# A change to a kernel

A Trainium2 kernel in Tile for eight cores. Each change is traced through the code before it is run; then its result is given, and at the end why.

## The inputs

From the reference program:

~~~python
D_MODEL = 2048
BATCH = 1
SEQ = 256
DEPTH = 2
HEAD_DIM = 128
ROPE_THETA = 10000.0
NORM_EPS = 1e-6
A_HEADS = 8
A_WIDTH = A_HEADS * HEAD_DIM
DIL_CONFIGS = ((128, 1), (512, 4), (2048, 16))
B_HEADS = 4
B_VDIM = 2 * HEAD_DIM
B_WIDTH = B_HEADS * B_VDIM
Q_BLOCK = 128
C_HEADS = D_MODEL // HEAD_DIM
C_WIDTH = C_HEADS * HEAD_DIM
MOBA_BLOCK = 256
MOBA_TOPK = 3
MOBA_Q_CHUNK = 16
AB_IN = 3 * A_WIDTH + 3 * B_WIDTH + (A_WIDTH + B_WIDTH)
C_IN = 4 * C_WIDTH
N_AB = (DEPTH + 1) // 2
N_C = DEPTH // 2
kernel_name = "hybrid_dilated_diff_moba_gated"
_drawn_inputs = setup_float32
def setup_float32(seed: int = 0) -> dict:
    key = jax.random.key(0)
    ks = jax.random.split(key, 10)
    f32 = jnp.float32
    x = jax.random.normal(ks[0], (BATCH, SEQ, D_MODEL), f32)
    norm_ab = 1.0 + 0.02 * jax.random.normal(ks[1], (N_AB, D_MODEL), f32)
    w_in_ab = jax.random.normal(ks[2], (N_AB, D_MODEL, AB_IN), f32) * D_MODEL ** -0.5
    w_out_ab = jax.random.normal(ks[3], (N_AB, A_WIDTH + B_WIDTH, D_MODEL), f32) * (A_WIDTH + B_WIDTH) ** -0.5
    lam_ab = 0.1 * jax.random.normal(ks[4], (N_AB, 4, HEAD_DIM), f32)
    subln_ab = 1.0 + 0.02 * jax.random.normal(ks[5], (N_AB, B_VDIM), f32)
    norm_c = 1.0 + 0.02 * jax.random.normal(ks[6], (N_C, D_MODEL), f32)
    w_in_c = jax.random.normal(ks[7], (N_C, D_MODEL, C_IN), f32) * D_MODEL ** -0.5
    w_out_c = jax.random.normal(ks[8], (N_C, C_WIDTH, D_MODEL), f32) * C_WIDTH ** -0.5
    final_norm = 1.0 + 0.02 * jax.random.normal(ks[9], (D_MODEL,), f32)
    return {"x": x, "norm_ab": norm_ab, "w_in_ab": w_in_ab, "w_out_ab": w_out_ab,
            "lam_ab": lam_ab, "subln_ab": subln_ab, "norm_c": norm_c, "w_in_c": w_in_c,
            "w_out_c": w_out_c, "final_norm": final_norm}
def setup_float32(seed=0):
    import zlib
    import numpy as np
    out = dict(_drawn_inputs(seed))
    spreads = {}
    factors = {'norm_ab': 4.14, 'subln_ab': 8.0, 'norm_c': 8.0, 'final_norm': 2.788}
    for name, (base, spread) in spreads.items():
        noise = np.random.default_rng([zlib.crc32(name.encode()), seed]).standard_normal(out[name].shape)
        drawn = base * np.exp(spread * noise) if base else spread * noise
        out[name] = __import__('jax').numpy.asarray(drawn.astype(out[name].dtype))
    for name, factor in factors.items():
        out[name] = (out[name] * factor).astype(out[name].dtype)
    return out
def setup_inputs():
    return {k: jnp.asarray(v).astype(jnp.bfloat16) for k, v in setup_float32(0).items()}
~~~

## The kernel

This version passes the check below.

~~~python
import math
import numpy as np
import concourse.bass as bass
from concourse import mybir
BF = mybir.dt.bfloat16
F32 = mybir.dt.float32
H = mybir.dt.float16
ALU = mybir.AluOpType
ACTF = mybir.ActivationFunctionType
AX = mybir.AxisListType
NEG = -1.0e30
def input_shard_spec():
    return {}
def _tables():
    i = np.arange(128)[:, None]
    j = np.arange(128)[None, :]
    diag_rel = i - j
    off_rel = 128 + i - j
    def mult(rel):
        n = ((rel >= 0) & (rel <= 128)).astype(np.float64)
        n += (rel >= 0) & (rel % 4 == 0)
        n += (rel >= 0) & (rel % 16 == 0)
        return n
    with np.errstate(divide="ignore"):
        a_off, a_diag = (np.where(mult(r) > 0, np.log(mult(r)), NEG) for r in (off_rel, diag_rel))
    causal = np.where(diag_rel >= 0, 0.0, NEG)
    off = np.stack([a_off, np.zeros((128, 128))])
    diag = np.stack([a_diag, causal])
    mask = np.concatenate([off, diag], 2).astype(np.float32)
    inv = 1.0 / (10000.0 ** (np.arange(0, 128, 2, dtype=np.float64) / 128))
    ang = np.arange(256, dtype=np.float64)[None, :] * inv[:, None]
    s = 128.0 ** -0.25
    com = np.concatenate([np.cos(ang) * s, np.sin(ang) * s], 1).astype(np.float32)
    sc = np.zeros((2, 128, 8), np.float32)
    sc[0, :, 0] = 1.0
    sc[1, :, 1] = -1.0
    sc[0, :, 6] = 0.5
    sc[1, :, 2] = 0.5 * (1.0 - (0.8 - 0.6 * math.exp(0.0)))
    sc[1, :, 3] = 1.0 / 256
    sc[0, :, 4] = 1.0
    sc[1, :, 4] = 1e-6
    sc[1, :, 5] = 1.0
    return mask, com, sc
def kernel(tc, ins, outs):
    nc = tc.nc
    x = ins["x"]
    out = outs[0]
    w_ab, wo_ab, w_c, wo_c = ins["w_in_ab"], ins["w_out_ab"], ins["w_in_c"], ins["w_out_c"]
    lam_init = 0.8 - 0.6 * math.exp(0.0)
    mask_np, com_np, sc_np = _tables()
    mask_t = nc.inline_tensor(mask_np, name="t_mask")
    com_t = nc.inline_tensor(com_np, name="t_com")
    sc_t = nc.inline_tensor(sc_np, name="t_sc")
    V, S, T, G = nc.vector, nc.scalar, nc.tensor, nc.gpsimd
    ET = mybir.EngineType
    with tc.sbuf_pool(name="cst", bufs=1) as cst, tc.sbuf_pool(name="wk", bufs=2) as wk, tc.psum_pool(
        name="pm", bufs=5
    ) as pm, tc.psum_pool(name="ps", bufs=3) as ps, tc.manual_schedule(
        engines={ET.PE, ET.Activation, ET.DVE, ET.Pool}
    ):
        def ptile(shape, dt=F32, big=False):
            if big:
                return pm.tile(shape, dt, name="pmt", tag="pm")
            return ps.tile(shape, dt, name="pst", tag="ps")
        v16 = cst.tile([16, 128], BF, name="v16")
        v8 = cst.tile([8, 128], BF, name="v8")
        xt = cst.tile([128, 2, 2048], BF, name="xt")
        wab = [cst.tile([128, 16, 256], BF, name=f"wab{i}") for i in range(4)]
        wcc = [cst.tile([128, 16, 256], BF, name=f"wcc{i}") for i in range(4)]
        woab = cst.tile([128, 16, 256], BF, name="woab")
        wocc = cst.tile([128, 16, 256], BF, name="wocc")
        com = cst.tile([128, 512], F32, name="com")
        mask = cst.tile([128, 512], F32, name="mask")
        sc = cst.tile([128, 8], F32, name="sc")
        xown = cst.tile([128, 2, 256], BF, name="xown")
        gfin = cst.tile([128, 256], BF, name="gfin")
        nc.sync.dma_start(out=v16[:], in_=ins["norm_ab"][0].rearrange("(k p) -> k p", p=128))
        xr = x[0].rearrange("(b p) d -> p b d", p=128)
        def xload(eng, q):
            eng.dma_start(out=xt[:, :, 512 * q : 512 * q + 512], in_=xr[:, :, 512 * q : 512 * q + 512])
        xload(nc.scalar, 0)
        xload(nc.scalar, 1)
        pid = nc.sync.partition_id()
        cls = nc.sync.snap(pid // 4)
        c256 = nc.sync.snap(pid * 256)
        def wload(tile_, src, q, after=None):
            d = nc.sync.dma_start(
                out=tile_[:, 4 * q : 4 * q + 4, :], in_=src.rearrange("(k p) n -> p k n", p=128)[:, 4 * q : 4 * q + 4, :]
            )
            if after is not None:
                tc.add_manual_dep(
                    d.ins,
                    after.ins.name,
                    mybir.DependencyInfo(mybir.DependencyClass.Sync, mybir.DependencyReason.DATA),
                    reason="leave the DMA queue to the exchange",
                )
        offs_ab = [cls * 2048 + c256, cls * 2048 + c256 + 1024, cls * 2048 + c256 + 2048, c256 + 6144]
        srcs_ab = [w_ab[0][:, bass.ds(nc.sync.snap(o), 256)] for o in offs_ab]
        srcs_c = [w_c[0][:, bass.ds(nc.sync.snap(c256 + 2048 * g), 256)] for g in range(4)]
        wload(wab[0], srcs_ab[0], 0)
        xload(nc.sync, 2)
        wload(wab[0], srcs_ab[0], 1)
        xload(nc.sync, 3)
        wload(wab[0], srcs_ab[0], 2)
        wload(wab[0], srcs_ab[0], 3)
        for q in range(4):
            wload(wab[1], srcs_ab[1], q)
            if q == 0:
                nc.sync.dma_start(out=com[0:64], in_=com_t[:, :])
        nc.sync.dma_start(out=sc[:], in_=sc_t[bass.ds(cls, 1)].rearrange("a p n -> (a p) n"))
        nc.sync.dma_start(out=v8[0:2, :], in_=ins["norm_c"][0][bass.ds(c256, 256)].rearrange("(k p) -> k p", p=128))
        nc.sync.dma_start(out=v8[2:4, :], in_=ins["subln_ab"][0].rearrange("(k p) -> k p", p=128))
        nc.sync.dma_start(out=v8[4:8, :], in_=ins["lam_ab"][0])
        nc.sync.dma_start(out=mask[:, 0:256], in_=mask_t[bass.ds(cls, 1)].rearrange("a p n -> (a p) n"))
        for q in range(4):
            wload(wab[2], srcs_ab[2], q)
        for q in range(4):
            wload(wab[3], srcs_ab[3], q)
        nc.sync.dma_start(out=xown[:], in_=x[0][:, bass.ds(c256, 256)].rearrange("(b p) d -> p b d", p=128))
        nc.sync.dma_start(out=gfin[:], in_=ins["final_norm"][bass.ds(c256, 256)].partition_broadcast(128))
        so_ab = wo_ab[0][:, bass.ds(c256, 256)]
        so_c = wo_c[0][:, bass.ds(c256, 256)]
        for q in range(4):
            wload(woab, so_ab, q)
        late = [(wcc[g], srcs_c[g], q) for g in (1, 0, 2, 3) for q in range(4)] + [(wocc, so_c, q) for q in range(4)]
        for _ in range(2):
            wload(*late.pop(0))
        def load_more(n, after):
            for _ in range(n):
                wload(*late.pop(0), after)
        warm = cst.tile([128, 512], BF, name="warm")
        idf = cst.tile([128, 128], F32, name="idf")
        idb = cst.tile([128, 128], BF, name="idb")
        idh = cst.tile([128, 128], H, name="idh")
        onesf = cst.tile([128, 128], F32, name="onesf")
        onesb = cst.tile([128, 1], BF, name="onesb")
        mhalf = cst.tile([128, 2], F32, name="mhalf")
        V.memset(warm[:], 0.0)
        V.memset(mask[:, 256:512], 0.0)
        G.memset(onesf[:], 1.0)
        G.affine_select(idf[:], onesf[:], [[-1, 128]], ALU.is_equal, 0.0, base=0, channel_multiplier=1)
        G.affine_select(mask[:, 384:512], mask[:, 384:512], [[-1, 128]], ALU.is_ge, NEG, base=0, channel_multiplier=1)
        V.memset(onesb[:], 1.0)
        V.memset(mhalf[:], -0.5)
        V.tensor_copy(idb[:], idf[:])
        V.tensor_copy(idh[:], idf[:])
        def keep_warm(n):
            dm = ptile([128, 512])
            for _ in range(n):
                T.matmul(dm[:], lhsT=warm[:, 0:128], rhs=warm[:], start=True, stop=True)
        gab = cst.tile([128, 16], F32, name="gab")
        xg = cst.tile([128, 16, 256], H, name="xg")
        ssx = cst.tile([128, 2, 4], F32, name="ssx")
        def squares(q):
            for b in range(2):
                junk = wk.tile([128, 512], BF, name="junk")
                S.activation(junk[:], xt[:, b, 512 * q : 512 * q + 512], ACTF.Square, accum_out=ssx[:, b, q : q + 1])
        keep_warm(6)
        p0 = ptile([128, 16], BF)
        T.transpose(p0[:], v16[:], idb[0:16, 0:16])
        V.tensor_copy(gab[:], p0[:])
        def x_block(q, h):
            pt = ptile([128, 2, 256], BF)
            for k in range(2):
                for b in range(2):
                    c0 = 512 * q + 256 * h + 128 * k
                    T.transpose(pt[:, k, 128 * b : 128 * b + 128], xt[:, b, c0 : c0 + 128], idb[:])
            for k in range(2):
                kk = 4 * q + 2 * h + k
                V.tensor_scalar(xg[:, kk, :], pt[:, k, :], gab[:, kk : kk + 1], None, ALU.mult)
        pq = ptile([128, 2, 2, 128], big=True)
        def q_mm(ks):
            for k in ks:
                for f in range(2):
                    T.matmul(pq[:, f], lhsT=wab[0][:, k, 128 * f : 128 * f + 128], rhs=xg[:, k, :], start=k == 0 and f == 0, stop=k == 15 and f == 1)
        cosT, sinT = com[:, 0:256], com[:, 256:512]
        tab = [cst.tile([128, 3, 2, 128], F32, name=f"tab{i}") for i in range(2)]
        rcol = [cst.tile([128, 2], F32, name=f"rcol{i}") for i in range(2)]
        def rstd(ss, layer, bs):
            n = len(bs)
            rc = rcol[layer][:, bs[0] : bs[0] + n]
            ms = wk.tile([128, n], F32, name=f"ms{layer}")
            V.tensor_scalar(ms[:], ss, 1.0 / 2048, 1e-6, ALU.mult, ALU.add)
            G.tensor_tensor(rc, ms[:], mhalf[:, 0:n], ALU.pow)
            def diag():
                dg = wk.tile([128, n, 128], F32, name="dgr")
                for i in range(n):
                    V.tensor_scalar(dg[:, i, :], idf[:], rc[:, i : i + 1], None, ALU.mult)
                return dg
            return diag
        def tables(dg, layer, bs):
            n = len(bs)
            pr = ptile([128, n, 128])
            T.matmul(pr[:], lhsT=onesf[:], rhs=dg[:], start=True, stop=True)
            t = tab[layer][:, :, bs[0] : bs[0] + n, :]
            prf = pr[:].rearrange("p n t -> p (n t)")
            tok = slice(128 * bs[0], 128 * (bs[0] + n))
            V.tensor_tensor(t[:, 0].rearrange("p n t -> p (n t)"), prf, cosT[:, tok], ALU.mult)
            V.tensor_tensor(t[:, 1].rearrange("p n t -> p (n t)"), prf, sinT[:, tok], ALU.mult)
            S.copy(t[:, 2].rearrange("p n t -> p (n t)"), prf)
        def rope_mul(psq, cr, sr):
            shape = [128] + list(psq.shape[1:])
            t1 = wk.tile(shape, F32, name=f"t1_{len(shape)}", bufs=2)
            t2 = wk.tile(shape, F32, name=f"t2_{len(shape)}", bufs=2)
            V.tensor_tensor(t1[:], psq, cr, ALU.mult)
            def rest(part=None):
                if part != 1:
                    V.tensor_tensor(t2[0:64], psq[64:128], sr[0:64], ALU.mult)
                if part != 0:
                    V.tensor_tensor(t2[64:128], psq[0:64], sr[64:128], ALU.mult)
            return t1, t2, rest
        def rope(psq, cr, sr, dst, add):
            t1, t2, rest = rope_mul(psq, cr, sr)
            rest()
            add.tensor_tensor(dst, t1[:], t2[:], ALU.add)
        def scores(b, qk):
            nj = 128 * (b + 1)
            sp = ptile([128, 2, nj])
            for s in range(2):
                for jb in range(b + 1):
                    T.matmul(sp[:, s, 128 * jb : 128 * jb + 128], lhsT=qk[b][:, s], rhs=qk[jb][:, 2 + s], start=True, stop=True)
            return sp
        def softmax(b, sp, msk, lam, hook=None):
            nj = 128 * (b + 1)
            neg = wk.tile([128, 2, nj], F32, name=f"neg{b}", bufs=1)
            nm = wk.tile([128, 2], F32, name="nm")
            den = wk.tile([128, 2], F32, name="den")
            pp = wk.tile([128, 2, nj], H, name=f"pp{b}")
            for s in range(2):
                V.tensor_tensor_reduce(
                    neg[:, s], sp[:, s], msk[:, 128 * (1 - b) : 256], -1.0, 3.0e38, ALU.add, ALU.min, nm[:, s : s + 1]
                )
                S.activation(pp[:, s], neg[:, s], ACTF.Exp, bias=nm[:, s : s + 1], scale=-1.0, accum_out=den[:, s : s + 1])
            if hook:
                hook()
            rd = wk.tile([128, 2], F32, name="rd")
            V.reciprocal(rd[:], den[:])
            pn = wk.tile([128, 2, nj], H, name=f"pn{b}")
            V.tensor_scalar(pn[:, 0], pp[:, 0], rd[:, 0:1], None, ALU.mult)
            if lam is not None:
                V.tensor_scalar(pn[:, 1], pp[:, 1], rd[:, 1:2], lam[:], ALU.mult, ALU.mult)
            else:
                V.tensor_scalar(pn[:, 1], pp[:, 1], rd[:, 1:2], None, ALU.mult)
            return pn
        def ptrans(b, pn, cross):
            ptp = ptile([128, 2, b + 1, 128])
            for hh in range(2):
                for jb in range(b + 1):
                    o = ptp[:, hh, jb, :]
                    js = slice(128 * jb, 128 * jb + 128)
                    T.matmul(o, lhsT=pn[:, hh, js], rhs=idh[:], start=True, stop=cross is None)
                    if cross is not None:
                        T.matmul(o, lhsT=pn[:, 1 - hh, js], rhs=cross[:], start=False, stop=True)
            pts = wk.tile([128, 2, b + 1, 128], H, name=f"pts{b}")
            S.copy(pts[:], ptp[:])
            return pts
        def pv(b, pts, vs):
            po = ptile([128, 2, 128])
            for hh in range(2):
                for jb in range(b + 1):
                    T.matmul(
                        po[:, hh, :], lhsT=vs[jb][:, 128 * hh : 128 * hh + 128], rhs=pts[:, hh, jb, :], start=jb == 0, stop=jb == b
                    )
            return po
        def proj(rhs, w, f, n, pt=None):
            pt = pt if pt is not None else ptile([128, n], big=True)[:]
            for k in range(16):
                T.matmul(pt, lhsT=w[:, k, 128 * f : 128 * f + 128], rhs=rhs(k), start=k == 0, stop=k == 15)
            return pt
        def vmm(pvt, lhs, w, ks):
            for k in ks:
                T.matmul(pvt[:], lhsT=lhs(k), rhs=w[:, k, :], start=k == 0, stop=k == 15)
        def vout(pvt, rc, tag):
            vs = cst.tile([128, 256], H, name=f"v{tag}")
            S.activation(vs[:], pvt[:], ACTF.Copy, scale=rc)
            return vs
        def gate_in(pz, rb):
            zs = wk.tile([128, 128], F32, name="zs", bufs=4)
            V.tensor_tensor(zs[:], pz, rb, ALU.mult)
            return zs
        def gate_th(zs):
            th = wk.tile([128, 128], F32, name="th", bufs=4)
            S.activation(th[:], zs[:], ACTF.Tanh, scale=0.5)
            return th
        def gate_out(zs, th, dst):
            V.scalar_tensor_tensor(dst, th[:], 1.0, zs[:], ALU.add, ALU.mult)
        yab_r = [cst.tile([128, 8, 256], H, name=f"yabr{b}") for b in range(2)]
        x1_r = [cst.tile([128, 8, 129], F32, name=f"x1r{b}") for b in range(2)]
        yc0_r = cst.tile([128, 8, 256], H, name="yc0r")
        yc1_r = [cst.tile([128, 8, 128], H, name=f"yc1r{f}") for f in range(2)]
        x20_r = cst.tile([128, 8, 129], F32, name="x20r")
        x21_r = [cst.tile([128, 8, 65], F32, name=f"x21r{f}") for f in range(2)]
        bufs = (*yab_r, *x1_r, yc0_r, *yc1_r, x20_r, *x21_r)
        with tc.collective(replica_groups=[list(range(8))], shared_outs=[t[:] for t in bufs], sems=len(bufs)) as cc:
            nsem = iter(cc.sems)
            def allgather(dst, src):
                sem = next(nsem)
                inc = cc.remote_dma_broadcast_einops(dst[:], src if isinstance(src, bass.AP) else src[:], remote_sem=sem, repeat="R p f -> S p R f")
                cc.wait_inc(sem, inc, acquire=[dst[:]])
            xa = lambda k: xg[:, k, :]
            xb = [lambda k, b=b: xg[:, k, 128 * b : 128 * b + 128] for b in range(2)]
            qka = cst.tile([128, 4, 2, 128], F32, name="qka")
            qk = [qka[:, :, b, :] for b in range(2)]
            def k_mm(pk, b, f, ks):
                for k in ks:
                    T.matmul(pk, lhsT=wab[1][:, k, 128 * f : 128 * f + 128], rhs=xb[b](k), start=k == 0, stop=k == 15)
            def cs(b):
                return [tab[0][:, i, b].unsqueeze(1).to_broadcast([128, 2, 128]) for i in range(2)]
            def q_rope(b):
                rope(pq[:, :, b], *cs(b), qka[:, 0:2, b], G)
            ssc = wk.tile([128, 2], F32, name="ssc")
            def stats(b):
                V.tensor_reduce(ssc[:, b : b + 1], ssx[:, b, :], AX.X, ALU.add)
                return rstd(ssc[:, b : b + 1], 0, [b])
            for q in range(4):
                squares(q)
            S.copy(com[64:128], com[0:64])
            S.activation(com[0:64, 256:512], com[0:64, 256:512], ACTF.Copy, scale=-1.0)
            for i in range(4):
                x_block(i // 2, i % 2)
            q_mm(range(4))
            x_block(2, 0)
            x_block(2, 1)
            q_mm(range(4, 8))
            x_block(3, 0)
            dg0 = stats(0)
            x_block(3, 1)
            dg1 = stats(1)
            q_mm(range(8, 14))
            tables(dg0(), 0, [0])
            q_mm(range(14, 16))
            q_rope(0)
            dgt1 = dg1()
            pk = [ptile([128, 128], big=True) for f in range(2)]
            pk1 = ptile([128, 2, 128], big=True)
            for k in range(12):
                for f in range(2):
                    k_mm(pk[f][:], 0, f, [k])
            k_mm(pk1[:, 0], 1, 0, range(8))
            for f in range(2):
                k_mm(pk[f][:], 0, f, range(12, 16))
            k_mm(pk1[:, 0], 1, 0, range(8, 16))
            kr = [rope_mul(pk[0][:], tab[0][:, 0, 0], tab[0][:, 1, 0])]
            kr[0][2]()
            kr.append(rope_mul(pk[1][:], tab[0][:, 0, 0], tab[0][:, 1, 0]))
            V.tensor_tensor(qka[:, 2, 0], kr[0][0][:], kr[0][1][:], ALU.add)
            kr[1][2]()
            V.tensor_tensor(qka[:, 3, 0], kr[1][0][:], kr[1][1][:], ALU.add)
            vc = cst.tile([128, 8], F32, name="vc")
            lp = wk.tile([128, 2], F32, name="lp")
            le = wk.tile([128, 2], F32, name="le")
            lamA = cst.tile([128, 1], F32, name="lamA")
            gsub = cst.tile([128, 2], F32, name="gsub")
            beta = cst.tile([128, 1], BF, name="beta")
            dx = cst.tile([128, 128], H, name="dx")
            p1 = ptile([128, 8], BF)
            T.transpose(p1[:], v8[:], idb[0:8, 0:8])
            V.tensor_copy(vc[:], p1[:])
            G.tensor_scalar(beta[:], onesf[:, 0:1], sc[:, 3:4], None, ALU.mult)
            G.tensor_scalar(dx[:], idf[:], sc[:, 5:6], None, ALU.mult)
            V.tensor_tensor(lp[:, 0:1], vc[:, 4:5], vc[:, 5:6], ALU.mult)
            V.tensor_tensor(lp[:, 1:2], vc[:, 6:7], vc[:, 7:8], ALU.mult)
            pv0 = ptile([128, 256], big=True)
            vmm(pv0, xb[0], wab[2], range(4))
            sp0 = ptile([128, 2, 128])
            T.matmul(sp0[:, 0], lhsT=qk[0][:, 0], rhs=qk[0][:, 2], start=True, stop=True)
            vmm(pv0, xb[0], wab[2], range(4, 6))
            T.matmul(sp0[:, 1], lhsT=qk[0][:, 1], rhs=qk[0][:, 3], start=True, stop=True)
            pl = ptile([128, 2])
            T.matmul(pl[:], lhsT=onesf[:], rhs=lp[:], start=True, stop=True)
            vmm(pv0, xb[0], wab[2], range(6, 10))
            def consts():
                V.tensor_tensor(lamA[:], le[:, 0:1], le[:, 1:2], ALU.subtract)
                V.tensor_scalar(lamA[:], lamA[:], lam_init, None, ALU.add)
                V.tensor_scalar(lamA[:], lamA[:], sc[:, 1:2], sc[:, 0:1], ALU.mult, ALU.add)
                tables(dgt1, 0, [1])
                vmm(pv0, xb[0], wab[2], range(10, 16))
            S.activation(le[:], pl[:], ACTF.Exp)
            pn0 = softmax(0, sp0, mask[:, 0:256], lamA, consts)
            V.tensor_scalar(gsub[:], vc[:, 2:4], sc[:, 2:3], sc[:, 6:7], ALU.mult, ALU.add)
            va = [vout(pv0, rcol[0][:, 0:1], "a0")]
            def ab_tail(po):
                sq = wk.tile([128, 2, 128], BF, name="sq")
                S.activation(sq[:], po[:], ACTF.Square)
                og = wk.tile([128, 2, 128], F32, name="og")
                for hh in range(2):
                    S.activation(og[:, hh, :], po[:, hh, :], ACTF.Copy, scale=gsub[:, hh : hh + 1])
                return sq, og
            def ab_rs(sq):
                pss = ptile([128, 1])
                for hh in range(2):
                    T.matmul(pss[:], lhsT=sq[:, hh, :], rhs=beta[:], start=hh == 0, stop=hh == 1)
                ms = wk.tile([128, 1], F32, name="msn")
                V.tensor_scalar(ms[:], pss[:], sc[:, 4:5], None, ALU.add)
                rs = wk.tile([128, 1], F32, name="rsn")
                G.tensor_tensor(rs[:], ms[:], mhalf[:, 0:1], ALU.pow)
                return rs
            def ab_y(og, rs, pz, rb, mid, nload):
                zs = wk.tile([128, 2, 128], F32, name="zs2")
                th = wk.tile([128, 2, 128], F32, name="th2")
                zo = wk.tile([128, 2, 128], F32, name="zo")
                u = wk.tile([128, 2, 128], F32, name="u", bufs=1)
                dst = wk.tile([128, 2, 128], H, name="yt")
                dg = wk.tile([128, 128], F32, name="dgn")
                for f in range(2):
                    V.tensor_tensor(zs[:, f], pz[f], rb, ALU.mult)
                    S.activation(th[:, f], zs[:, f], ACTF.Tanh, scale=0.5)
                V.tensor_scalar(dg[:], idf[:], rs[:], None, ALU.mult)
                V.tensor_tensor(zo[:], zs[:], og[:], ALU.mult)
                mid()
                rsm = ptile([128, 128])
                T.matmul(rsm[:], lhsT=onesf[:], rhs=dg[:], start=True, stop=True)
                for f in range(2):
                    V.scalar_tensor_tensor(u[:, f], th[:, f], 1.0, zo[:, f], ALU.add, ALU.mult)
                last = V.tensor_tensor(dst[:], u[:], rsm[:].unsqueeze(1).to_broadcast([128, 2, 128]), ALU.mult)
                load_more(nload, last)
                return dst[:].rearrange("p f t -> p (f t)")
            def gates_in(pz, rb):
                return [gate_in(pz[f], rb) for f in range(2)]
            def gates_out(zs):
                gz = wk.tile([128, 2, 128], F32, name="gz")
                th = [gate_th(zs[f]) for f in range(2)]
                for f in range(2):
                    gate_out(zs[f], th[f], gz[:, f])
                return gz
            rb = [tab[0][:, 2, b] for b in range(2)]
            pz0 = ptile([128, 128], big=True)
            def z_mm(pt, b, f, ks):
                for k in ks:
                    T.matmul(pt, lhsT=wab[3][:, k, 128 * f : 128 * f + 128], rhs=xb[b](k), start=k == 0, stop=k == 15)
            pts0 = ptrans(0, pn0, dx)
            q_rope(1)
            pz1 = ptile([128, 128], big=True)
            z_mm(pz0[:], 0, 0, range(8))
            po = pv(0, pts0, va)
            sq, og = ab_tail(po)
            z_mm(pz0[:], 0, 0, range(8, 12))
            z_mm(pz1[:], 0, 1, range(6))
            rs = ab_rs(sq)
            z_mm(pz1[:], 0, 1, range(6, 12))
            z_mm(pz0[:], 0, 0, range(12, 16))
            z_mm(pz1[:], 0, 1, range(12, 16))
            allgather(yab_r[0], ab_y(og, rs, [pz0[:], pz1[:]], rb[0], lambda: k_mm(pk1[:, 1], 1, 1, range(16)), 5))
            rope(pk1[:], *cs(1), qka[:, 2:4, 1], V)
            pv1 = ptile([128, 256], big=True)
            vmm(pv1, xb[1], wab[2], range(16))
            va.append(vout(pv1, rcol[0][:, 1:2], "a1"))
            sp1 = scores(1, qk)
            pn1 = softmax(1, sp1, mask[:, 0:256], lamA)
            x1b = [cst.tile([128, 2, 128], H, name=f"x1b{b}") for b in range(2)]
            def outproj(b, fill):
                pay = cst.tile([128, 129], F32, name=f"x1p{b}")
                payh = pay[:, 0:128].bitcast(H)
                sq = wk.tile([128, 2, 128], BF, name="sqx")
                pxs = []
                for f in range(2):
                    px = ptile([128, 128], big=True)
                    pxs.append(px)
                    T.matmul(px[:], lhsT=xown[:, b, 128 * f : 128 * f + 128], rhs=idb[:], start=True, stop=False)
                    for k in range(16):
                        T.matmul(
                            px[:],
                            lhsT=woab[:, k, 128 * f : 128 * f + 128],
                            rhs=yab_r[b][:, k // 2, 128 * (k % 2) : 128 * (k % 2) + 128],
                            start=False,
                            stop=k == 15,
                        )
                    S.activation(sq[:, f], px[:], ACTF.Square)
                    if f == 0:
                        V.tensor_scalar(payh[:, 0:128], px[:], vc[:, 0:1], None, ALU.mult)
                        fill(-1)
                    else:
                        S.activation(payh[:, 128:256], px[:], ACTF.Copy, scale=vc[:, 1:2])
                fill(0)
                pss = ptile([128, 1])
                for f in range(2):
                    T.matmul(pss[:], lhsT=sq[:, f, :], rhs=onesb[:], start=f == 0, stop=f == 1)
                last = V.tensor_copy(pay[:, 128:129], pss[:])
                allgather(x1_r[b], pay)
                load_more(5 if b == 0 else len(late), last)
                fill(1)
                for f in range(2):
                    S.copy(x1b[b][:, f], pxs[f][:])
            pts1 = []
            pz1 = [ptile([128, 128], big=True)[:] for f in range(2)]
            def z1_mm(f, ks):
                for k in ks:
                    T.matmul(pz1[f], lhsT=wab[3][:, k, 128 * f : 128 * f + 128], rhs=xb[1](k), start=k == 0, stop=k == 15)
            def fill0(i):
                if i == 0:
                    z1_mm(0, range(6))
                elif i == 1:
                    pts1.append(ptrans(1, pn1, dx))
                    z1_mm(0, range(6, 16))
            outproj(0, fill0)
            po = pv(1, pts1[0], va)
            sq, og = ab_tail(po)
            z1_mm(1, range(8))
            rs = ab_rs(sq)
            z1_mm(1, range(8, 16))
            allgather(yab_r[1], ab_y(og, rs, pz1, rb[1], lambda: keep_warm(3), 4))
            xc = [lambda k, b=b: x1_r[b][:, k // 2, 64 * (k % 2) : 64 * (k % 2) + 64].bitcast(H) for b in range(2)]
            qkc = [cst.tile([128, 4, 128], H, name=f"qkc{b}") for b in range(2)]
            rbc = [tab[1][:, 2, b] for b in range(2)]
            def c_pre(b):
                ssc = wk.tile([128, 1], F32, name="sscc")
                V.tensor_reduce(ssc[:], x1_r[b][:, :, 128:129], AX.XY, ALU.add)
                return rstd(ssc[:], 1, [b])()
            def c_qk(b, dgc, hook=None):
                cr, sr = (tab[1][:, i, b].unsqueeze(1).to_broadcast([128, 2, 128]) for i in range(2))
                pk = ptile([128, 2, 128], big=True)
                proj(xc[b], wcc[1], 0, 128, pk[:, 0])
                if hook:
                    hook()
                if b == 1:
                    tables(dgc, 1, [b])
                proj(xc[b], wcc[1], 1, 128, pk[:, 1])
                pq = ptile([128, 2, 128], big=True)
                proj(xc[b], wcc[0], 0, 128, pq[:, 0])
                if b == 0:
                    tables(dgc, 1, [b])
                rope(pk[:], cr, sr, qkc[b][:, 2:4], V)
                proj(xc[b], wcc[0], 1, 128, pq[:, 1])
                rope(pq[:], cr, sr, qkc[b][:, 0:2], V)
            def c_y(po, f, gz, dst):
                V.scalar_tensor_tensor(dst, po, 0.5, gz[:, f], ALU.mult, ALU.mult)
            c_qk(0, c_pre(0))
            vcl = []
            pvc0 = ptile([128, 256], big=True)
            def fill1(i):
                if i == -1:
                    return
                vmm(pvc0, xc[0], wcc[2], range(4) if i == 0 else range(4, 16))
            outproj(1, fill1)
            sp = scores(0, qkc)
            vcl.append(vout(pvc0, rcol[1][:, 0:1], "c0"))
            pn = softmax(0, sp, mask[:, 256:512], None)
            dgc1 = c_pre(1)
            pz = [proj(xc[0], wcc[3], f, 128) for f in range(2)]
            zs = gates_in(pz, rbc[0])
            pts = ptrans(0, pn, None)
            gz0 = gates_out(zs)
            def c0_out():
                po = pv(0, pts, vcl)
                yt = cst.tile([128, 256], H, name="ytc0")
                for f in range(2):
                    c_y(po[:, f], f, gz0, yt[:, 128 * f : 128 * f + 128])
                allgather(yc0_r, yt)
            c_qk(1, dgc1, c0_out)
            pz = [proj(xc[1], wcc[3], f, 128) for f in range(2)]
            sp = scores(1, qkc)
            zs = None
            neg = wk.tile([128, 2, 256], F32, name="neg1", bufs=1)
            nm = wk.tile([128, 2], F32, name="nm")
            den = wk.tile([128, 2], F32, name="den")
            rd = wk.tile([128, 2], F32, name="rd")
            pp = wk.tile([128, 2, 256], H, name="pp1")
            pn = wk.tile([128, 2, 256], H, name="pn1")
            for h in range(2):
                V.tensor_tensor_reduce(
                    neg[:, h], sp[:, h], mask[:, 256:512], -1.0, 3.0e38, ALU.add, ALU.min, nm[:, h : h + 1]
                )
                S.activation(pp[:, h], neg[:, h], ACTF.Exp, bias=nm[:, h : h + 1], scale=-1.0, accum_out=den[:, h : h + 1])
            zs = gates_in(pz, rbc[1])
            for h in range(2):
                V.reciprocal(rd[:, h : h + 1], den[:, h : h + 1])
                V.tensor_scalar(pn[:, h], pp[:, h], rd[:, h : h + 1], None, ALU.mult)
            def vh_mm(pvt, h, ks):
                for k in ks:
                    T.matmul(pvt[:], lhsT=xc[1](k), rhs=wcc[2][:, k, 128 * h : 128 * h + 128], start=k == 0, stop=k == 15)
            px0 = ptile([128, 256], big=True)
            def p4_0(ks):
                for k in ks:
                    T.matmul(
                        px0[:],
                        lhsT=yc0_r[:, k // 2, 128 * (k % 2) : 128 * (k % 2) + 128],
                        rhs=wocc[:, k, :],
                        start=k == 0,
                        stop=False,
                    )
            pvh = [ptile([128, 128], big=True) for h in range(2)]
            vh = [cst.tile([128, 128], H, name=f"vc1{h}") for h in range(2)]
            ptp = [None, None]
            pth = [cst.tile([128, 2, 128], H, name=f"pth{h}") for h in range(2)]
            gz1 = wk.tile([128, 2, 128], F32, name="gz")
            def pt_h(h):
                ptp[h] = ptile([128, 2, 128])
                for jb in range(2):
                    T.matmul(ptp[h][:, jb], lhsT=pn[:, h, 128 * jb : 128 * jb + 128], rhs=idh[:], start=True, stop=True)
                S.copy(pth[h][:], ptp[h][:])
            def gz_h(h):
                gate_out(zs[h], gate_th(zs[h]), gz1[:, h])
            def pv_h(h):
                po = ptile([128, 128])
                T.matmul(po[:], lhsT=vcl[0][:, 128 * h : 128 * h + 128], rhs=pth[h][:, 0], start=True, stop=False)
                T.matmul(po[:], lhsT=vh[h][:], rhs=pth[h][:, 1], start=False, stop=True)
                yt = cst.tile([128, 128], H, name=f"ytc1{h}")
                c_y(po[:], h, gz1, yt[:])
                allgather(yc1_r[h], yt)
            vh_mm(pvh[0], 0, range(16))
            S.activation(vh[0][:], pvh[0][:], ACTF.Copy, scale=rcol[1][:, 1:2])
            vh_mm(pvh[1], 1, range(8))
            pt_h(0)
            gz_h(0)
            vh_mm(pvh[1], 1, range(8, 16))
            S.activation(vh[1][:], pvh[1][:], ACTF.Copy, scale=rcol[1][:, 1:2])
            pt_h(1)
            pv_h(0)
            gz_h(1)
            p4_0(range(4))
            pv_h(1)
            p4_0(range(4, 16))
            def x2_out(px, f0, nf, pay):
                n = 128 * nf
                junk = wk.tile([128, n], BF, name="junk2")
                S.activation(junk[:], px[:], ACTF.Square, accum_out=pay[:, 64 * nf : 64 * nf + 1])
                pb = pay[:, 0 : 64 * nf].bitcast(BF)
                V.tensor_tensor(pb, px[:], gfin[:, 128 * f0 : 128 * f0 + n], ALU.mult)
            for f in range(2):
                T.matmul(px0[:, 128 * f : 128 * f + 128], lhsT=x1b[0][:, f, :], rhs=idh[:], start=False, stop=f == 1)
            pay0 = cst.tile([128, 129], F32, name="x2p0")
            x2_out(px0, 0, 2, pay0)
            allgather(x20_r, pay0)
            pxh = [ptile([128, 128], big=True) for f in range(2)]
            for f in range(2):
                T.matmul(pxh[f][:], lhsT=x1b[1][:, f, :], rhs=idh[:], start=True, stop=False)
            for f in range(2):
                for r in range(8):
                    T.matmul(
                        pxh[f][:], lhsT=yc1_r[0][:, r, :], rhs=wocc[:, 2 * r, 128 * f : 128 * f + 128], start=False, stop=False
                    )
            for f in range(2):
                for r in range(8):
                    T.matmul(
                        pxh[f][:],
                        lhsT=yc1_r[1][:, r, :],
                        rhs=wocc[:, 2 * r + 1, 128 * f : 128 * f + 128],
                        start=False,
                        stop=r == 7,
                    )
                pay = cst.tile([128, 65], F32, name=f"x2p1{f}")
                x2_out(pxh[f], f, 1, pay)
                allgather(x21_r[f], pay)
            def final_rstd(parts, nh):
                ms = None
                for i, p in enumerate(parts):
                    ss = wk.tile([128, 1], F32, name=f"ssf{i}")
                    V.tensor_reduce(ss[:], p[:, :, nh // 2 : nh // 2 + 1], AX.XY, ALU.add)
                    m = wk.tile([128, 1], F32, name=f"msf{i}")
                    if ms is None:
                        V.tensor_scalar(m[:], ss[:], 1.0 / 2048, 1e-6, ALU.mult, ALU.add)
                    else:
                        V.scalar_tensor_tensor(m[:], ss[:], 1.0 / 2048, ms[:], ALU.mult, ALU.add)
                    ms = m
                rc = wk.tile([128, 1], F32, name="rcf")
                G.tensor_tensor(rc[:], ms[:], mhalf[:, 0:1], ALU.pow)
                return rc
            def final_out(b, parts, nh, rc, on_dve, r0, r1):
                ot = cst.tile([128, r1 - r0, 256], BF, name=f"ot{b}{r0}")
                for i, p in enumerate(parts):
                    o = ot[:, :, nh * i : nh * i + nh]
                    src = p[:, r0:r1, 0 : nh // 2].bitcast(BF)
                    if on_dve:
                        V.tensor_scalar(o, src, rc[:], None, ALU.mult)
                    else:
                        S.activation(o, src, ACTF.Copy, scale=rc[:])
                q = nc.sync if on_dve else nc.scalar
                q.dma_start(
                    out=out[0, 128 * b : 128 * b + 128, 256 * r0 : 256 * r1], in_=ot[:].rearrange("p r f -> p (r f)")
                )
            rc0 = final_rstd([x20_r], 256)
            final_out(0, [x20_r], 256, rc0, True, 0, 3)
            final_out(0, [x20_r], 256, rc0, False, 3, 6)
            rc1 = final_rstd(x21_r, 128)
            final_out(0, [x20_r], 256, rc0, True, 6, 8)
            final_out(1, x21_r, 128, rc1, True, 0, 2)
            final_out(1, x21_r, 128, rc1, False, 6, 8)
            final_out(1, x21_r, 128, rc1, True, 2, 6)
~~~

## The check

Each version is built for the chip and then run in the instruction-level simulator with its race detector on. The run must end, and the outputs must be finite and agree with the reference within bounds. A version can fail by a data race, a semaphore race, a deadlock, NaN or inf, wrong values, a read of memory that it has not written, or a refusal by the build. The simulator fills memory that was never written with NaN and refuses most reads of bytes that still belong to an earlier tile. Tile gives a tile its slot at its first write; tiles of one tag take their slots in the order in which the code first writes them, while other ready work may be reordered; a deadlock over slots is found when the kernel is built.

## Change 1, to the kernel above

~~~diff
--- before.py
+++ after.py
@@ -74,11 +74,11 @@
         sc = cst.tile([128, 8], F32, name="sc")
         xown = cst.tile([128, 2, 256], BF, name="xown")
         gfin = cst.tile([128, 256], BF, name="gfin")
-        nc.sync.dma_start(out=v16[:], in_=ins["norm_ab"][0].rearrange("(k p) -> k p", p=128))
         xr = x[0].rearrange("(b p) d -> p b d", p=128)
         def xload(eng, q):
             eng.dma_start(out=xt[:, :, 512 * q : 512 * q + 512], in_=xr[:, :, 512 * q : 512 * q + 512])
-        xload(nc.scalar, 0)
+        xload(nc.sync, 0)
+        nc.scalar.dma_start(out=v16[:], in_=ins["norm_ab"][0].rearrange("(k p) -> k p", p=128))
         xload(nc.scalar, 1)
         pid = nc.sync.partition_id()
         cls = nc.sync.snap(pid // 4)
@@ -123,8 +123,6 @@
         for q in range(4):
             wload(woab, so_ab, q)
         late = [(wcc[g], srcs_c[g], q) for g in (1, 0, 2, 3) for q in range(4)] + [(wocc, so_c, q) for q in range(4)]
-        for _ in range(2):
-            wload(*late.pop(0))
         def load_more(n, after):
             for _ in range(n):
                 wload(*late.pop(0), after)
@@ -326,9 +324,8 @@
             dg0 = stats(0)
             x_block(3, 1)
             dg1 = stats(1)
-            q_mm(range(8, 14))
+            q_mm(range(8, 16))
             tables(dg0(), 0, [0])
-            q_mm(range(14, 16))
             q_rope(0)
             dgt1 = dg1()
             pk = [ptile([128, 128], big=True) for f in range(2)]
@@ -385,8 +382,9 @@
                 og = wk.tile([128, 2, 128], F32, name="og")
                 for hh in range(2):
                     S.activation(og[:, hh, :], po[:, hh, :], ACTF.Copy, scale=gsub[:, hh : hh + 1])
-                return sq, og
-            def ab_rs(sq):
+                rog = wk.tile([128, 2, 128], F32, name="rog")
+                return sq, og, rog
+            def ab_rs(sq, og, rog, rb):
                 pss = ptile([128, 1])
                 for hh in range(2):
                     T.matmul(pss[:], lhsT=sq[:, hh, :], rhs=beta[:], start=hh == 0, stop=hh == 1)
@@ -394,8 +392,9 @@
                 V.tensor_scalar(ms[:], pss[:], sc[:, 4:5], None, ALU.add)
                 rs = wk.tile([128, 1], F32, name="rsn")
                 G.tensor_tensor(rs[:], ms[:], mhalf[:, 0:1], ALU.pow)
+                V.tensor_tensor(rog[:], og[:], rb.unsqueeze(1).to_broadcast([128, 2, 128]), ALU.mult)
                 return rs
-            def ab_y(og, rs, pz, rb, mid, nload):
+            def ab_y(rog, rs, pz, rb, mid, nload):
                 zs = wk.tile([128, 2, 128], F32, name="zs2")
                 th = wk.tile([128, 2, 128], F32, name="th2")
                 zo = wk.tile([128, 2, 128], F32, name="zo")
@@ -405,8 +404,8 @@
                 for f in range(2):
                     V.tensor_tensor(zs[:, f], pz[f], rb, ALU.mult)
                     S.activation(th[:, f], zs[:, f], ACTF.Tanh, scale=0.5)
+                    V.tensor_tensor(zo[:, f], pz[f], rog[:, f], ALU.mult)
                 V.tensor_scalar(dg[:], idf[:], rs[:], None, ALU.mult)
-                V.tensor_tensor(zo[:], zs[:], og[:], ALU.mult)
                 mid()
                 rsm = ptile([128, 128])
                 T.matmul(rsm[:], lhsT=onesf[:], rhs=dg[:], start=True, stop=True)
@@ -428,19 +427,19 @@
             def z_mm(pt, b, f, ks):
                 for k in ks:
                     T.matmul(pt, lhsT=wab[3][:, k, 128 * f : 128 * f + 128], rhs=xb[b](k), start=k == 0, stop=k == 15)
+            z_mm(pz0[:], 0, 0, range(5))
             pts0 = ptrans(0, pn0, dx)
             q_rope(1)
             pz1 = ptile([128, 128], big=True)
-            z_mm(pz0[:], 0, 0, range(8))
+            z_mm(pz0[:], 0, 0, range(5, 12))
             po = pv(0, pts0, va)
-            sq, og = ab_tail(po)
-            z_mm(pz0[:], 0, 0, range(8, 12))
-            z_mm(pz1[:], 0, 1, range(6))
-            rs = ab_rs(sq)
-            z_mm(pz1[:], 0, 1, range(6, 12))
+            norm = ab_tail(po)
+            z_mm(pz1[:], 0, 1, range(7))
+            rs = ab_rs(*norm, rb[0])
             z_mm(pz0[:], 0, 0, range(12, 16))
-            z_mm(pz1[:], 0, 1, range(12, 16))
-            allgather(yab_r[0], ab_y(og, rs, [pz0[:], pz1[:]], rb[0], lambda: k_mm(pk1[:, 1], 1, 1, range(16)), 5))
+            z_mm(pz1[:], 0, 1, range(7, 16))
+            allgather(yab_r[0], ab_y(norm[2], rs, [pz0[:], pz1[:]], rb[0], lambda: k_mm(pk1[:, 1], 1, 1, range(10)), 5))
+            k_mm(pk1[:, 1], 1, 1, range(10, 16))
             rope(pk1[:], *cs(1), qka[:, 2:4, 1], V)
             pv1 = ptile([128, 256], big=True)
             vmm(pv1, xb[1], wab[2], range(16))
@@ -477,7 +476,7 @@
                     T.matmul(pss[:], lhsT=sq[:, f, :], rhs=onesb[:], start=f == 0, stop=f == 1)
                 last = V.tensor_copy(pay[:, 128:129], pss[:])
                 allgather(x1_r[b], pay)
-                load_more(5 if b == 0 else len(late), last)
+                load_more(7 if b == 0 else len(late), last)
                 fill(1)
                 for f in range(2):
                     S.copy(x1b[b][:, f], pxs[f][:])
@@ -494,11 +493,11 @@
                     z1_mm(0, range(6, 16))
             outproj(0, fill0)
             po = pv(1, pts1[0], va)
-            sq, og = ab_tail(po)
+            norm = ab_tail(po)
             z1_mm(1, range(8))
-            rs = ab_rs(sq)
+            rs = ab_rs(*norm, rb[1])
             z1_mm(1, range(8, 16))
-            allgather(yab_r[1], ab_y(og, rs, pz1, rb[1], lambda: keep_warm(3), 4))
+            allgather(yab_r[1], ab_y(norm[2], rs, pz1, rb[1], lambda: keep_warm(3), 4))
             xc = [lambda k, b=b: x1_r[b][:, k // 2, 64 * (k % 2) : 64 * (k % 2) + 64].bitcast(H) for b in range(2)]
             qkc = [cst.tile([128, 4, 128], H, name=f"qkc{b}") for b in range(2)]
             rbc = [tab[1][:, 2, b] for b in range(2)]
~~~

### Trace

1. The diff, in order.
 - `v16` load moves from the sync to the scalar queue; `xload(…, 0)` moves to sync.
 - The loop popping two entries of `late` before any exchange goes.
 - `q_mm(range(8, 16))` now precedes `tables(dg0(), 0, [0])`.
 - `ab_tail` names a new `wk` tile `rog`, [128, 2, 128] F32; `ab_rs` gains `V.tensor_tensor(rog[:], og[:], rb…)`.
 - `ab_y` forms `zo[:, f]` from `pz[f]` and `rog[:, f]`.
 - `z_mm` pieces of `pz0`/`pz1` are re-split; `k_mm` into `pk1[:, 1]` becomes 10 + 6.
 - `load_more(5…)` becomes 7 for b == 0.
 - The b = 1 call sites follow.

2. Do the moved loads still feed their readers? `v16` is written by a DMA and read by `T.transpose(p0[:], v16[:], …)`; `xt[:, :, 0:512]` by `squares(0)` and `x_block`. Both tiles keep their names, and Tile derives each wait from the tile access, whichever queue issues. SP and ACT both issue plain copies. Closed.

3. Does `late` still supply every weight before it is read? It holds 16 + 4 = 20 entries: wcc[1] 0–3, wcc[0] 4–7, wcc[2] 8–11, wcc[3] 12–15, wocc 16–19. The pops are now 5 (yab 0), 7 (x1 0, total 12), 4 (yab 1, total 16) and `len(late)` = 4 (x1 1). `c_qk(0, …)` follows the 16th and needs 0–7. `fill1(0)` runs before the last pop and reads k 0–3 of wcc[2], whose entries are 8–11. `p4_0` reads wocc after all 20. Each `after` is a DVE instruction earlier in the code, and none of those waits on a weight of its own batch. Closed by 16 ≥ 12.

4. The q group: `pq` starts at k = 0, f = 0 and stops at k = 15, f = 1. The trips are 0–3, 4–7, 8–15, so each k occurs once. `xg` 14 and 15 come from `x_block(3, 1)`, above the call. `q_rope(0)` is still below both the matmuls and `tables`. No fault.

5. The z groups: `pz0` gets 0–4, 5–11, 12–15; `pz1` gets 0–6, 7–15. Each is sixteen trips with one start and one stop, all before `ab_y` reads them. `k_mm` writes `pk1[:, 1]` with 0–9 in `mid`, then 10–15; the start at k = 0 clears the bank's bits, but `pk1[:, 0]` had already finished, and data are not cleared. The `rsm` matmul between the parts lies in another tile, hence another bank. `rope(pk1[:], …)` follows k = 15.

6. Could the earlier first write of `pz0` lock the `pm` slots? The order of first writes is pq, pk[0], pk[1], pk1, pv0, then pz0 as the sixth of five slots. pk[0] and pk[1] were last read by the `kr` ropes, which precede the scores. If pq's slot were taken instead, PE would wait for `q_rope(1)` on DVE, which needs tab 0 for b = 1, made in `consts`, and not `ptrans`. No cycle either way. The `ps` sequence ptp, po, pss, rsm is unchanged.

7. The new operands: `rog` is SBUF × SBUF on DVE, with `og` written by both `S.activation` calls and `rb` by `S.copy` in `tables`. `zo[:, f]` has a single PSUM input, `pz[f]`, and one SBUF input, all at partition 0, F32. The value is pz·(og·rb), where it was (pz·rb)·og. Every read byte has an earlier writer. Closed numerically.

8. Does `rog` fit? At 1024 B and `bufs=2` it adds 2048 B. The `cst` tiles, in bytes per partition, padded to 32:
 - v16 and v8 512, xt 8192, ten weight tiles 81920, com and mask 4096, sc 32, xown 1024, gfin 512: 96288.
 - warm 1024, idf 512, idb and idh 512, onesf 512, onesb and mhalf 64, gab 64, xg 8192, ssx 32, tab 6144, rcol 64: 113408.
 - gather buffers 8192 + 8256 + 4096 + 4096 + 4128 + 4160: 146336.
 - qka 4096, vc/lamA/gsub/beta 128, dx 256, va0/va1/vc0 1536, vc10/vc11 512, x1b 1024, x1p 1088, qkc 2048: 157024.
 - ytc0 512, pth 1024, ytc1 512, x2p 1120, six ot tiles 8192: 168384.

9. The `wk` tiles, times their bufs:
 - junk 2048, ms 128, dgr 1024, t1/t2 of both ranks 6144, neg 3072, nm/den/rd 192: 12608.
 - pp 3072, pn 3072, pts 3072, zs and th 4096, ssc/lp/le 192: 26112.
 - sq 1024, og 2048, rog 2048, msn/rsn 128, zs2/th2/zo 6144, u 1024, yt 1024, dgn 1024: 40576.
 - gz 2048, sqx 1024, sscc 64, junk2 1024, five final columns 320: 45056.

 The sum is 168384 + 45056 = 213440.

10. Against the limit: the Trainium skill's SBUF page gives 224 KiB active per partition and about 208 KiB once 16 KiB of DMA descriptor scratch is reserved, that is 229376 − 16384 = 212992. Without `rog` the total is 211392, which fits with 1600 to spare. With `rog` it is 448 over. No tag was dropped: `zo` and `og` both stay. The page words 208 as approximate, so the exact figure carries some doubt. The `bufs=1` on `neg` and `u` agrees with a pool already kept tight.

11. Weighing: the dataflow, group flags, load order and slots close. The one open place is space, and it is met when slots are laid out, before any run. The 2048 B of `rog` exceed the 1600 B that remained, so the forecast is a refusal for lack of SBUF; the small margin leaves room for a pass if the usable size is slightly larger.

Verdict before the run: the build refuses it (chance of passing: 32 in 100).

### Result

The version was refused by the build.

~~~text
ValueError: Not enough space for pool "wk" with 44 kb per partition, max_allocated=0 in MemoryType.SB. There was 43.40625 kb per partition left
Pool allocated at kernel.py:68
~~~

## Trying a fix

Steps 8 to 10 found it. The refused pool "wk" needs 44 kb, exactly step 9's 45056 bytes; 43.40625 kb is 44448 bytes, so 608 are missing. Change 1's `rog` takes 2048. Giving it `bufs=1`, as `u` has, returns 1024 and keeps the new product.

~~~diff
--- before.py
+++ after.py
@@ -383,5 +383,5 @@
                 for hh in range(2):
                     S.activation(og[:, hh, :], po[:, hh, :], ACTF.Copy, scale=gsub[:, hh : hh + 1])
-                rog = wk.tile([128, 2, 128], F32, name="rog")
+                rog = wk.tile([128, 2, 128], F32, name="rog", bufs=1)
                 return sq, og, rog
             def ab_rs(sq, og, rog, rb):
~~~

The pool falls to 44032 bytes, 416 below what was left. The second `rog` is first written in the b = 1 `ab_rs`; the first is last read by the `zo` products of the b = 0 `ab_y`, earlier on the same DVE, so one slot makes no cycle. The refusal could have hidden a PSUM slot deadlock, since `pz0` now starts before `q_rope(1)`, but `pk[0]` is already free or `q_rope(1)` can proceed without `ptrans`. A pass is expected. Chance of passing: 88 in 100.

The patched version passed the check.

The pass confirms that `wk` fits at the recounted 44032 bytes and that the single slot and the early start of `pz0` bring no deadlock; the patched version was not run on a chip. It cures the fault for the check. Only the second slot of `rog` is given up: DVE alone writes and reads that tile, in order, so no overlap between engines is lost. The printed lines show no other place to mend.

## Why change 1 failed

By the tile pool's behaviour, which the refusal bears out, each distinct tag reserves its `bufs` slots, even when the lifetimes of different tags do not overlap. `zo` and `og` keep their own tags, so `rog` reuses nothing of theirs. Before the change there was no such tag: `wk` needed 43008 B, which left 1440 B.

On a chip. The build refuses this version, so no program exists and nothing reaches a chip.

The trace in hindsight. The forecast was right and reached by the real cause; step 9 decided it.

Step 10 is false in "448 over" and "1600 to spare": the build's figures give 608 over, and 1440 spare without `rog`. Step 11 repeats "the 1600 B that remained"; it was 1440. The gap is 160 B. The listed `cst` tiles recount to 168384, so those bytes lie in the assumed 212992 limit or in something not printed.

Step 10's doubt about the approximate limit is settled by the refusal. The patched version keeps the data loads, group splits and slot order of the change, and its pass agrees with steps 2 to 7.

To carry over. When a change brings a new tag into a pool with little room, multiply its padded bytes per partition by its `bufs` (the tile's own where it gives one, else the pool's) and compare with the space left, even if its lifetime looks short.
